# A change to a kernel

A Trainium2 kernel in raw Bass. Each change is traced through the code before it is run; then its result is given, and at the end why.

## The inputs

From the reference program:

~~~python
D_MODEL = 1024
BATCH = 1
SEQ = 512
DEPTH = 1
CHUNK = 128
RET_HEADS = 4
RET_DK = 128
RET_DV = 256
RET_QK_W = RET_HEADS * RET_DK
RET_V_W = RET_HEADS * RET_DV
SGU_GROUPS = 4
SGU_W = 1024
SGU_GW = SGU_W // SGU_GROUPS
D_FF = 2816
CONV_W = 3
ROPE_BASE = 10000.0
EPS = 1e-6
IN_SPLITS = (RET_QK_W, RET_QK_W, RET_V_W, RET_V_W, SGU_W, SGU_W, D_MODEL, D_MODEL)
IN_W = sum(IN_SPLITS)
HEAD_DIM = 64
A_HEADS = 8
A_KV_HEADS = 2
IDX_HEADS = 8
IDX_DIM = 64
TOPK_MAX = 256
B_HEADS = 8
B_KV_HEADS = 2
WINDOW = 128
Q_BLOCK = 128
D_FF_2 = 4 * D_MODEL
ROPE_THETA = 10000.0
RMS_EPS = 1e-6
LN_EPS = 1e-6
A_Q = A_HEADS * HEAD_DIM
A_KV = A_KV_HEADS * HEAD_DIM
IDX_Q = IDX_HEADS * IDX_DIM
B_Q = B_HEADS * HEAD_DIM
B_KV = B_KV_HEADS * HEAD_DIM
SPLIT_SIZES = (A_Q, A_KV, A_KV, IDX_Q, IDX_DIM, IDX_HEADS, B_Q, B_KV, B_KV, D_MODEL, D_MODEL)
D_IN = sum(SPLIT_SIZES)
_drawn_inputs = setup_inputs
def setup_inputs(seed=0):
    out = dict(first_inputs(seed))
    for name, value in second_inputs(seed + 1).items():
        if name != "x":
            out[name + "_2"] = value
    return out
def setup_inputs(seed=0):
    import zlib
    import numpy as np
    out = dict(_drawn_inputs(seed))
    spreads = {}
    factors = {'sgu_ln_b': 3.733,
     'b_spatial': 4.121,
     'conv_b': 3.042,
     'attn_norm_w_2': 8.0,
     'idx_k_norm_w_2': 8.0,
     'idx_k_norm_b_2': 8.0,
     'sinks_2': 41.012,
     'mlp_norm_w_2': 4.093,
     'final_norm_w_2': 8.05}
    for name, (base, spread) in spreads.items():
        noise = np.random.default_rng([zlib.crc32(name.encode()), seed]).standard_normal(out[name].shape)
        drawn = base * np.exp(spread * noise) if base else spread * noise
        out[name] = __import__('jax').numpy.asarray(drawn.astype(out[name].dtype))
    for name, factor in factors.items():
        out[name] = (out[name] * factor).astype(out[name].dtype)
    return out
~~~

## The kernel

This version passes the check below. Parts that the changes do not touch are left out, as marked.

~~~python
import concourse.bass as bass
from concourse import mybir
from contextlib import ExitStack
P = 128
D = 1024
# ... lines 6 to 11 stand in the diff
FB = FF // P
FF2 = 4096
HD = 64
# ... lines 15 to 18 left out
LOWEST = -3.0e38
# ... lines 20 to 33 left out
TILE = [0, 1, 2, 3, 3, 2, 1, 0]
# ... lines 35 to 49 left out
        step = []
# ... lines 51 to 67 left out
    for p, step in enumerate(ATTENTION):
# ... lines 69 to 75 left out
    return kind not in ("values", "sums", "o_split")
# ... lines 77 to 83 left out
TICKETS = [("h1", 8), ("qkvg", 8), ("conv_cols", 1), ("spatial_T", 1), ("vg", 12), ("qk_T", 8), ("g_end", 4), ("ret", 24), ("sv", 8),
           ("u", 8), ("o_T", 8), ("mix", 8), ("a_ret", 8), ("y_ret", 8), ("a_sgu", 8), ("y_sgu", 8),
           ("out1", 8), ("h2", 8), ("up1", 2 * FB), ("down1", 8), ("h3", 8),
           ("kv_iq", 4), ("iq_ik", 4), ("b_q", 4), ("b_kv_0", 2), ("i_T", 5), ("b_kv_1", 2),
           ("index1", 8), ("g_b_0", 1), ("index2", 8), ("g_b_1", 1), ("index3", 8), ("g_b_2", 1), ("b_T", 5),
# ... lines 89 to 95 stand in the diff
    at, out = 0, {}
    for name, n in parts:
# ... lines 98 to 100 left out
T0, N_TICKETS = starts(TICKETS)
# ... lines 102 to 116 left out
BANK = banks()
TURN = [BANK[:t].count(BANK[t]) for t in range(N_TICKETS)]
# ... lines 119 to 125 stand in the diff
    for phase, u in JOINT.items():
        slot[u], slot[u + 1] = (phase, 0), u % 2
        free[u], free[u + 1] = u - 1, u
        if phase in NEXT:
# ... lines 130 to 149 left out
    for phase, h in (("out1", "h2"), ("down1", "h3"), ("out2", "h4")):
        o, h, k = T0[phase], T0[h], T0["kv_iq"]
        after = [o, o + 1, o + 2, o + 3, o + 4, h, h + 1, o + 5, o + 6, h + 2, h + 3, o + 7]
# ... lines 153 to 159 left out
PRODUCTS = ("A11 B11", "A12 B21", "S1 T1", "S2 T2", "S4 B22", "S3 T3", "A22 T4")
LOADS = ("B11", "B21", "B12", "B22")
CHAIN = {0: "a", 1: "b", 2: "c", 3: "a", 4: "c", 5: "a", 6: "a"}
OPENS = (0, 1, 2)
TO_X = ((0, 0), (0, 0), (2, 1), (0, 1), (0, 1), (2, 1), (2, 0))
VECTOR_LOW = (2, 3, 5, 6)
# ... lines 166 to 168 left out
    up = [[("up", q, j) for j in range(4)] for q in range(FF2_Q)]
# ... lines 170 to 174 left out
STREAM = second_mlp()
AT = {step: v for v, step in enumerate(STREAM)}
RAW_SLOTS, W_SLOTS, A_SLOTS = 5, 3, 3
def low_count(v):
    by_vector = [kind == "down" and n in VECTOR_LOW for kind, _, n in STREAM]
    return by_vector[v], by_vector[:v + 1].count(by_vector[v])
def raw_places():
    free = [(None, s) for s in range(RAW_SLOTS)]
    place, turn, after, used = {}, {}, {}, [0] * RAW_SLOTS
    for v, (kind, q, j) in enumerate(STREAM):
# ... lines 185 to 194 left out
PLACE, RAW_TURN, RAW_AFTER = raw_places()
HELD = {"B11": "B11", "B21": "B21", "B12": "B12", "B22": "B22", "T1": "B11", "T2": "B11", "T3": "B12", "T4": "B21"}
TOKEN_SUMS = ("S3", "S1", "S2", "S4")
def tail_banks():
    out = []
    for kind, q, j in STREAM:
        for k in range(2):
            if kind == "up":
                out.append((2 + 2 * (j % 2) if q == 0 else 2 if j == 0 else 6 * (q % 2)) + k)
            else:
# ... lines 205 to 210 stand in the diff
    def up(self, instruction):
        instruction.then_inc(self.sem, 1)
        self.n += 1
    def wait(self):
        if self.n:
            self.engine.wait_ge(self.sem, self.n)
    def take(self, n=1):
        self.n += n
        self.engine.wait_ge(self.sem, self.n)
def two_blocks(nc: bass.Bass, a, out: bass.AP):
# ... lines 221 to 225 left out
    with ctx:
        BASE = (nc.sbuf_base + 31) // 32 * 32
        KB = 1024
        def at(name, shape, offset, dt=f32):
            return nc.alloc_sbuf_tensor_at(name, shape, dt, offset=int(BASE + offset))
# ... lines 231 to 233 left out
        h_added = at("h_added", [P, KT, S], 16 * KB)
        h_rows = at("h_rows", [P, KT, S], 32 * KB)
        raw = at("raw", [P, 2, UNIT], 48 * KB)
        w_hi = at("w_hi", [P, 2, UNIT], 64 * KB, f32r)
        w_lo = at("w_lo", [P, 2, UNIT], 80 * KB, f32r)
        gain = at("gain", [P, 2, D], 96 * KB)
# ... lines 240 to 246 left out
        A = small0 + 3776 + 832
        eps = cells[:, 0:1]
        rms = cells[:, 160:168]
        rstd = cells[:, 168:176]
        sq = cells[:, 4:8]
# ... lines 252 to 288 left out
        sgu_gate = at("sgu_gate", [P, KT, S], A)
# ... lines 290 to 298 stand in the diff
        ib = at("ib", [P, NT, IB_W], ib0)
# ... lines 300 to 338 left out
        a_hi = at("a_hi", [P, A_SLOTS, 4, S // 2], A + 64 * KB, f32r)
        a_lo = at("a_lo", [P, A_SLOTS, 4, S // 2], A + 76 * KB, f32r)
        s3 = at("s3", [P, 4, S // 2], 96 * KB)
        spare_at = {"out1": ((80, 88), (64, 72)), "down1": ((0, 8), (16, 24)), "out2": ((16, 24), (48, 56))}
# ... lines 343 to 348 stand in the diff
            return tail_raw[PLACE[kind, q, name]]
# ... lines 350 to 364 left out
        ps = ctx.enter_context(nc.psum_tensor("ps", [P, 8, S], f32))
        def sem(name):
            return ctx.enter_context(nc.semaphore(name))
# ... lines 368 to 372 left out
        hi_given = sem("hi_given")
        unit_split = sem("unit_split")
# ... lines 375 to 382 left out
        unit_started = sem("unit_started")
        psum_ready = sem("psum_ready")
        evacuated = [sem(f"evacuated{b}") for b in range(8)]
# ... lines 386 to 390 left out
        x_added = sem("x_added")
# ... lines 392 to 412 left out
        gated = sem("gated")
        f_hi_made = sem("f_hi_made")
        f_made = sem("f_made")
# ... lines 416 to 424 left out
        ri_made = sem("ri_made")
# ... lines 426 to 431 stand in the diff
        tail_started = sem("tail_started")
# ... lines 433 to 435 left out
        summed = {name: sem(f"summed_{name}") for name in ("T1", "T3", "T4")}
# ... lines 437 to 442 left out
        def bank(t):
            return ps[:, BANK[t], :]
        def await_psum(engine, t, i=0):
            engine.wait_ge(psum_ready, i * 8 + (ORDER[t] + 1))
        def await_evacuated(engine, t, i=0):
            engine.wait_ge(evacuated[BANK[t]], i + (TURN[t] + 1))
        def await_loaded(engine, kind, q, name):
            engine.wait_ge(tail_loaded[PLACE[kind, q, name]], 32 * RAW_TURN[kind, q, name])
        def await_sum(engine, q, name):
            if name == "T2":
                engine.wait_ge(t2_added, q + 1)
            else:
# ... lines 455 to 460 stand in the diff
        block = ctx.enter_context(nc.Block())
        @block.sync
        def _(sp):
            def load(u, src, k, i=0, per=0):
                if u >= 2 or per:
                    sp.wait_ge(unit_split, i * (2 * per) + 2 * (u - 1))
                if len(src.shape) == 4:
                    dst = raw[:, u % 2, :].rearrange("p (k h n) -> p k h n", k=k, h=2)
                    parts = [(dst[:, :, h, :], src[:, :, h, :]) for h in range(2)]
                else:
                    dst = raw[:, u % 2, 0:k * src.shape[2]].rearrange("p (k n) -> p k n", k=k)
                    parts = [(dst[:, h:h + k // 2, :], src[:, h:h + k // 2, :]) for h in (0, k // 2)]
                for h, (part, of) in enumerate(parts):
                    sp.dma_start(part, of).then_inc(raw_loaded[u % 2] if u or per else first_loaded[h], 16)
# ... lines 475 to 484 left out
            def rows(name):
                return a[name].rearrange("(k p) n -> p k n", p=P)
# ... lines 487 to 522 left out
            def long(phase, name, n, row0=0):
                w = rows(name)
                with sp.Fori(0, n // 2) as i:
                    for j in range(2):
                        load(U0[phase] + j, w[:, bass.ds(i * 4 + (row0 + 2 * j), 2), :], 2, i, 2)
                if n % 2:
                    load(U0[phase] + n - 1, w[:, row0 + 2 * n - 2:row0 + 2 * n, :], 2)
            long("out1", "w_out", 4)
            up = a["w_up"].rearrange("(k p) (h j n) -> p k h j n", p=P, h=2, n=P)
            with sp.Fori(0, FB // 2) as i:
# ... lines 533 to 539 stand in the diff
            load_wide2("kv_iq", IN2_AK)
            load_wide2("iq_ik", IN2_IQ2, IB_W)
            load_wide2("b_q", IN2_BQ)
# ... lines 543 to 589 left out
        def _(pool):
            def split(u, i=0, n=UNIT):
                s = u % 2
                hi, lo = slot_of(u)
                given = u in GIVEN
                if not given:
                    pool.wait_ge(raw_loaded[s], i * 32 + raw_count(u))
                    if u >= 2:
                        pool.wait_ge(unit_started, i * 2 + FREE[u])
                    nc.gpsimd.tensor_tensor(hi[:, 0:n], raw[:, s, 0:n], zero.broadcast_to([P, n]),
                                            ALU.add).then_inc(unit_hi, 1)
                pool.wait_ge(hi_given if given else unit_hi, i * 2 + hi_count(u))
                for half in range(2):
                    c = slice(half * n // 2, (half + 1) * n // 2)
                    nc.gpsimd.tensor_tensor(lo[:, c], raw[:, s, c], hi[:, c].bitcast(f32),
                                            ALU.subtract).then_inc(unit_split, 1)
            def split_all(u, end):
                if u % 2:
                    split(u)
                    u += 1
                with pool.Fori(0, (end - u) // 2) as i:
                    for s in range(2):
                        split(u + s, i)
                if (end - u) % 2:
                    split(end - 1)
# ... lines 615 to 617 left out
            pool.wait_ge(unit_split, 1)
            half = slice(UNIT // 2, UNIT)
            nc.gpsimd.tensor_tensor(w_lo[:, 0, half], raw[:, 0, half], w_hi[:, 0, half].bitcast(f32),
                                    ALU.subtract).then_inc(unit_split, 1)
            split(1)
# ... lines 623 to 630 stand in the diff
                split(u)
            def block(q, r, c):
                w_down2 = a["w_down2"].rearrange("(k p) n -> p k n", p=P)
                return w_down2[:, 8 * q + 4 * r:8 * q + 4 * r + 4, c * 512:c * 512 + 512]
            def sum_by_dma(q, name, addend):
                out = raw_part(q, name).rearrange("p (k n) -> p k n", k=4)
                for h in range(2):
                    half = slice(2 * h, 2 * h + 2)
                    pool.dma_start(out[:, half, :], addend[:, half, :], accum_op=ALU.add).then_inc(summed[name], 16)
# ... lines 640 to 659 left out
        def _(pe):
# ... lines 661 to 664 left out
            def three(dst, a_hi, a_lo, b_hi, b_lo, start, stop, onto=False):
                first = nc.tensor.matmul(dst, a_hi, b_hi, start=start, stop=False, skip_group_check=onto)
                nc.tensor.matmul(dst, a_hi, b_lo, start=False, stop=False, skip_group_check=onto)
                return first, nc.tensor.matmul(dst, a_lo, b_hi, start=False, stop=stop, skip_group_check=onto)
# ... lines 669 to 735 left out
            def unit_N(u, t, k, n, k0, start, stop, i=0, per=0, tiles=range(NT)):
                for tt in tiles:
                    if tt == tiles[0]:
                        hi, lo = weights(u, k, n, i, per, wait=tt == 0)
                    if start:
                        claim(t + tt, i)
                    tok = slice(tt * P, (tt + 1) * P)
                    for kk in range(k):
                        first, last = three(ps[:, BANK[t + tt], 0:n], hT_hi[:, k0 + kk, tok],
                                            hT_lo[:, k0 + kk, tok], hi[:, kk, :], lo[:, kk, :],
                                            start and kk == 0, stop and kk == k - 1)
                        if tt == 0 and kk == 0:
# ... lines 748 to 758 stand in the diff
                            claim(t + 2 * tt + half)
                        for kk in range(2):
                            cc = slice(half * 512, half * 512 + 512)
                            first, last = three(bank(t + 2 * tt + half), l_hi[:, k0 + kk, tok],
                                                l_lo[:, k0 + kk, tok], hi[:, kk, cc], lo[:, kk, cc],
                                                start and kk == 0, stop and kk == 1)
                            if tt == 0 and half == 0 and kk == 0:
                                first.then_inc(unit_started, 1)
                        if stop:
                            last.then_inc(psum_ready, 1)
            def last_two_L(u, t, k0, l_hi, l_lo, ready, phase):
# ... lines 770 to 772 left out
                for tt in range(NT):
                    tok = slice(tt * P, (tt + 1) * P)
                    for half in range(2):
                        cc = slice(half * 512, half * 512 + 512)
                        for kk in range(4):
                            hi, lo = both[kk // 2]
                            first, last = three(bank(t + 2 * tt + half), l_hi[:, k0 + kk, tok], l_lo[:, k0 + kk, tok],
                                                hi[:, kk % 2, cc], lo[:, kk % 2, cc], False, kk == 3)
                            if tt == 0 and half == 0 and kk % 2 == 0:
                                first.then_inc(unit_started, 1)
# ... lines 783 to 791 stand in the diff
                    for j in range(n - 2, n):
                        unit_L(U0[phase] + j, T0[phase], 2 * j, l_hi, l_lo, False, j == n - 1, ready)
            def transposes(t, blocks, width=P):
                claim(t)
                for n, src in enumerate(blocks):
                    k = src.shape[0]
                    last = nc.tensor.transpose(ps[:, BANK[t], n * width:n * width + width], src, ident[0:k, 0:k])
                last.then_inc(psum_ready, 1)
# ... lines 800 to 888 left out
            narrow("y_sgu", yT_hi, yT_lo, ready=lambda k: pe.wait_ge(lo_made, k + 1))
            long("out1", 4, mT_hi, mT_lo, ready=lambda k: pe.wait_ge(lo_made, KT + k + 1), after="h2")
# ... lines 891 to 894 left out
            with pe.Fori(1, FB // 4) as i:
                for j in range(4):
# ... lines 897 to 904 stand in the diff
                for t in range(base, base + n):
                    await_evacuated(pe, t)
# ... lines 907 to 1086 left out
        def _(act):
# ... lines 1088 to 1095 left out
            def give_hi(u, i=0, per=0, started=False, n=UNIT):
                s = u % 2
                act.wait_ge(raw_loaded[s], i * (16 * per) + raw_count(u))
                if started:
                    act.wait_ge(unit_started, FREE[u])
                nc.scalar.activation(slot_of(u)[0][:, 0:n], raw[:, s, 0:n], ACT.Copy).then_inc(hi_given, 1)
            def load_gain(n, src):
                act.dma_start(gain[:, n, :], src.partition_broadcast(P)).then_inc(gains_loaded, 16)
            def root_table():
                step.up(nc.scalar.activation(sq[:, 1:2], eps, ACT.Sqrt))
            def boundary(kind, tin, tout):
# ... lines 1107 to 1113 stand in the diff
                                                     ps[:, b:b + 2, :].rearrange("p b (k n) -> p (b k) n", k=4),
                                                     ACT.Square, accum_out=sq[:, 0:1]))
                        step.wait()
                        rms_out.up(nc.scalar.activation(rms[:, 2 * tt:2 * tt + 1], sq[:, 0:1], ACT.Sqrt,
                                                        bias=eps, scale=1.0 / D))
                    elif which == "B":
                        if kind == "plain":
                            for half in range(2):
                                await_evacuated(act, tin + 2 * tt + half)
# ... lines 1123 to 1234 left out
            for u in range(JOINT["out1"] + 1, U0["up1"] + 2):
                give_hi(u, started=True)
# ... lines 1237 to 1245 stand in the diff
                for c in range(2):
                    await_psum(act, t + c, i)
                    col = i * 4 + (j + c * FB)
# ... lines 1249 to 1274 stand in the diff
                evacuate(t, dst.rearrange("p (r g d) -> p g r d", r=4, g=2), ACT.Copy,
                         bank(t).rearrange("p (g r d) -> p g r d", g=2, r=4))
# ... lines 1277 to 1479 left out
        def _(dve):
            step = Count(dve, dve_step)
            rms_in = Count(dve, rms_made)
# ... lines 1483 to 1487 left out
            def boundary(kind, tin, tout, post, pre):
# ... lines 1489 to 1495 stand in the diff
                        for half in range(2):
                            t = tin + 2 * tt + half
                            V.scalar_tensor_tensor(h_added[:, 4 * half:4 * half + 4, tok],
# ... lines 1499 to 1501 left out
                                                   ALU.mult, ALU.mult).then_inc(evacuated[BANK[t]], 1)
                        for half in range(2):
                            await_evacuated(dve, tin + 2 * tt + half)
                        row = x[:, tt, :].rearrange("p (k n) -> p k n", k=KT)
# ... lines 1506 to 1731 left out
            gate_and_merge(T0["y_sgu"], sgu_gate, mT, mT, columns("a_sgu"), mT_hi, mT_lo, columns("y_ret"))
            dve.wait_ge(gains_loaded, 16 * 5)
# ... lines 1734 to 1740 stand in the diff
                    col = i * 4 + (j + c * FB)
                    dve.wait_ge(centre, i * 8 + (2 * j + c + 1))
                    V.scalar_tensor_tensor(tap[:, 1:S], ps[:, BANK[t + c], 0:S - 1], conv[:, 0, bass.ds(col, 1)],
                                           tap[:, 1:S], ALU.mult, ALU.add).then_inc(left, 1)
# ... lines 1745 to 1767 stand in the diff
            for tt in range(NT):
                await_evacuated(dve, T0["iq_ik"] + tt)
# ... lines 1770 to 1929 left out
            def take(v, k):
                kind, q, j = STREAM[v]
                e = 2 * v + k
                if kind == "up":
                    c = 2 * j + k
                    if q >= 2 and c == 0:
                        dve.wait_ge(a_lo_made, 7 * (q - 1))
                    dve.wait_ge(tail_ready, e + 1)
                    V.tensor_scalar(f2[q % 2][:, c, :], ps[:, TAIL_BANK[e], :], 0.0, None,
                                    ALU.max).then_inc(tail_taken, 1)
                else:
                    first, half = TO_X[j]
                    row = x[:, first + k, half * S:half * S + S]
                    dve.wait_ge(tail_taken, e)
                    dve.wait_ge(tail_ready, e + 1)
                    V.tensor_tensor(row, row, ps[:, TAIL_BANK[e], :],
                                    ALU.subtract if half else ALU.add).then_inc(tail_taken, 1)
# ... lines 1947 to 1950 left out
                V.tensor_tensor(out, out, raw_part(q, "B22"), ALU.add).then_inc(t2_added, 1)
# ... lines 1952 to 1957 left out
                    made = V.tensor_tensor(out, tokens_of(q, "A11"), tokens_of(q, "A21"), ALU.subtract)
# ... lines 1959 to 1961 left out
                    made = V.tensor_tensor(out, tokens_of(q, "A22"), out, ALU.subtract)
# ... lines 1963 to 1965 left out
                    made = V.scalar_tensor_tensor(out, tokens_of(q, "S1"), -1.0, out, ALU.mult, ALU.subtract)
# ... lines 1967 to 1969 left out
                    made = V.scalar_tensor_tensor(out, out, -1.0, tokens_of(q, "S2"), ALU.mult, ALU.subtract)
# ... lines 1971 to 2071 left out
~~~

## The check

Each version is built for the chip and then run in the instruction-level simulator with its race detector on. The run must end, and the outputs must be finite and agree with the reference within bounds. A version can fail by a data race, a semaphore race, a deadlock, NaN or inf, wrong values, a read of memory that it has not written, or a refusal by the build. The simulator fills memory that was never written with NaN and refuses most reads of bytes that still belong to an earlier tile. The race detector takes semaphore waits and drains, with what follows from them, as order. Queue order serves between TensorE's matmuls and transposes, except in the row-tile case below; on another engine it does not order a compute instruction's write after an earlier compute instruction's read, whatever the distance. It also counts as data races, when nothing orders them, two engines on one PSUM bank and 32-partition quadrant, reads included; two matmuls from different row tiles of one tiling mode into one bank and quadrant; and two Pool instructions in which different Q7 cores both read or both write the same 16 partitions, the cores being counted from each operand's start partition. A wait on an engine's compute instruction covers its earlier compute instructions. Most reads of SBUF or PSUM bytes last written under another tensor's name are refused, padding included.

## Change 1, to the kernel above

~~~diff
--- before.py
+++ after.py
@@ -6,6 +6,8 @@
 S = 512
 NT = S // P
 KT = D // P
+SETS = 2
+FS = SETS * 8
 RET_H, RET_DK, RET_DV = 4, 128, 256
 SGU_G = 4
 FF = 2816
@@ -89,7 +91,7 @@
            ("g_b_3", 5), ("a_q", 4), ("g_a", GA_IN), ("attention", len(TICKETED)), ("y_a", 8),
            ("out2", 8), ("h4", 8), ("up2", 4)]
 UNITS = [("qkvg", 12), ("sv", 4), ("u", 4), ("a_ret", 4), ("y_ret", 4), ("a_sgu", 4), ("y_sgu", 4),
-         ("out1", 4), ("up1", FB), ("down1", FB // 2), ("kv_iq", 2), ("iq_ik", 2), ("b_q", 2),
+         ("out1", 4), ("up1", FB), ("down1", (FB - FS) // 2), ("kv_iq", 2), ("iq_ik", 2), ("b_q", 2),
          ("b_kv", 1), ("g_b", 4), ("a_q", 2), ("g_a", 4), ("y_b", 2), ("y_a", 2), ("out2", 4),
          ("up2", 2)]
 def starts(parts):
@@ -119,7 +121,7 @@
 U0, N_UNITS = starts(UNITS)
 UNIT = 2048
 GIVEN = [0, *range(U0["out1"], N_UNITS)]
-JOINT = {phase: U0[phase] + n - 2 for phase, n in (("out1", 4), ("down1", FB // 2), ("out2", 4))}
+JOINT = {phase: U0[phase] + n - 2 for phase, n in (("out1", 4), ("down1", (FB - FS) // 2), ("out2", 4))}
 NEXT = {"out1": "up1", "down1": "kv_iq", "out2": "up2"}
 def slot_tables():
     slot, free = {u: u % 2 for u in range(N_UNITS)}, {u: u for u in range(N_UNITS)}
@@ -205,6 +207,21 @@
                 out.append({"a": 6 * (q % 2), "b": 2, "c": 4}[CHAIN[j]] + k)
     return out
 TAIL_BANK = tail_banks()
+SET_N = 7 * SETS
+SET_RAW = ({"B11": 2, "B21": 3, "B22": 0, "B12": 1}, {"B11": 0, "B21": 2, "B22": 1, "B12": 3})
+SET_LOADS = ("B11", "B21", "B22", "B12")
+SET_W = (2, 0, 1, 2, 0, 1, 2, 0, 1, 2, 1, 0, 2, 1)
+FREED_BY = {3: "B11", 4: "B22", 5: "B12", 6: "B21"}
+COPIED = tuple((0, n) for n in (0, 2, 3, 6))
+def set_bank(e):
+    q, n = divmod(e // 2, 7)
+    return BANK[T0["down1"] + {"a": 4 + 2 * q, "b": 0, "c": 2}[CHAIN[n]] + e % 2]
+def set_low(v):
+    by_vector = [w % 7 in VECTOR_LOW for w in range(SET_N)]
+    return by_vector[v], by_vector[:v + 1].count(by_vector[v])
+def set_taken(e):
+    by_copy = [divmod(f // 2, 7) in COPIED for f in range(2 * SET_N)]
+    return by_copy[e], by_copy[:e + 1].count(by_copy[e])
 class Count:
     def __init__(self, engine, sem):
         self.engine, self.sem, self.n = engine, sem, 0
@@ -290,9 +307,15 @@
         tables0 = A + 101728 - 4 * (STRIP + NT * 3 * RET_DK // 2)
         distance = at("distance", [P, STRIP], tables0)
         rope1 = at("rope1", [P, NT, 3, RET_DK // 2], tables0 + 4 * STRIP)
-        f_hi = at("f_hi", [P, FB, S], A, f32r)
-        f_lo = at("f_lo", [P, FB, S], A + 44 * KB, f32r)
-        taps = at("taps", [P, 2, 2, S], A + 88 * KB)
+        f = at("f", [P, FS, S], A)
+        f_hi = at("f_hi", [P, FB - FS, S], A + 32 * KB, f32r)
+        f_lo = at("f_lo", [P, FB - FS, S], A + 44 * KB, f32r)
+        taps = at("taps", [P, 2, 2, S], A + 56 * KB)
+        set_s3 = at("set_s3", [P, 4, S // 2], A + 56 * KB)
+        set_w3 = [at(f"set_{part}3", [P, UNIT], A + k * KB, f32r) for part, k in (("hi", 64), ("lo", 72))]
+        set_raw23 = [at(f"set_raw{n}", [P, UNIT], A + (64 + 8 * n) * KB) for n in (2, 3)]
+        set_a = [[at(f"set_{part}_{n}", [P, 4, S // 2], k * KB + 4 * KB * m, f32r) for m, part in enumerate(("a_hi", "a_lo"))]
+                 for n, k in enumerate((96, 32, 40))]
         ib0 = A + 8 * KB
         B2 = ib0 + 4 * NT * IB_W
         kn = at("kn", [P, NT, S], A)
@@ -343,6 +366,24 @@
         spare = {(phase, n): [at(f"{part}_{phase}_{n}", [P, UNIT], A + k * KB, f32r)
                               for part, k in zip(("spare_hi", "spare_lo"), pair)]
                  for phase, pairs in spare_at.items() for n, pair in enumerate(pairs)}
+        set_raw = [raw[:, U0["down1"] % 2, :], raw[:, 1 - U0["down1"] % 2, :]] + [tile[:, :] for tile in set_raw23]
+        def set_raw_of(v):
+            return set_raw[SET_RAW[v // 7][HELD[PRODUCTS[v % 7].split()[1]]]]
+        def set_slot(v):
+            s = (U0["down1"] + SET_W[v]) % 2
+            return (set_w3[0][:, :], set_w3[1][:, :]) if SET_W[v] == 2 else (w_hi[:, s, :], w_lo[:, s, :])
+        def set_tokens(q, name):
+            if name == "S3":
+                return set_s3[:, :, :]
+            k, t = {"A11": (0, 0), "S2": (0, 0), "A12": (1, 0), "S4": (1, 0), "A21": (0, 1), "S1": (0, 1),
+                    "A22": (1, 1)}[name]
+            return f[:, 8 * q + 4 * k:8 * q + 4 * k + 4, t * S // 2:(t + 1) * S // 2]
+        def set_row(e):
+            first, half = TO_X[e // 2 % 7]
+            tt = first + e % 2
+            return h_added[:, 4 * half:4 * half + 4, tt * P:(tt + 1) * P], half
+        def set_psum(e):
+            return ps[:, set_bank(e), :].rearrange("p (k n) -> p k n", k=4)
         def tail_raw_of(v):
             kind, q, j = STREAM[v]
             name = j if kind == "up" else HELD[PRODUCTS[j].split()[1]]
@@ -426,6 +467,18 @@
         o_made = sem("o_made")
         oTa_made = sem("oTa_made")
         values_made = [sem(f"values_made{g}") for g in range(KV_HEADS)]
+        set_loaded = [sem(f"set_loaded{s}") for s in range(4)]
+        set_hi = sem("set_hi")
+        set_lows = [sem("set_low_pool"), sem("set_low_dve")]
+        set_started = sem("set_started")
+        set_ready = sem("set_ready")
+        set_added = sem("set_added")
+        set_copied = sem("set_copied")
+        set_t2 = sem("set_t2")
+        set_summed = {name: sem(f"set_summed_{name}") for name in ("T1", "T3", "T4")}
+        set_tokens_added = sem("set_tokens_added")
+        set_a_hi = sem("set_a_hi")
+        set_a_lo = sem("set_a_lo")
         tail_loaded = [sem(f"tail_loaded{s}") for s in range(RAW_SLOTS)]
         tail_hi = sem("tail_hi")
         tail_low = [sem("tail_low_pool"), sem("tail_low_dve")]
@@ -455,6 +508,20 @@
                 engine.wait_ge(summed[name], 32 * (q + 1))
         def raw_part(q, name):
             return tail_raw[PLACE["down", q, HELD[name]]]
+        def await_set_loaded(engine, q, name):
+            slot = SET_RAW[q][name]
+            engine.wait_ge(set_loaded[slot], 32 * (q + 1))
+        def await_set_low(engine, v):
+            by_vector, n = set_low(v)
+            engine.wait_ge(set_lows[by_vector], n)
+        def await_set_sum(engine, q, name):
+            if name == "T2":
+                engine.wait_ge(set_t2, q + 1)
+            else:
+                engine.wait_ge(set_summed[name], 32 * (q + 1))
+        def await_set_taken(engine, e):
+            by_copy, n = set_taken(e)
+            engine.wait_ge(set_copied if by_copy else set_added, n)
         def await_low(engine, v):
             by_vector, n = low_count(v)
             engine.wait_ge(tail_low[by_vector], n)
@@ -533,7 +600,35 @@
                 for j in range(2):
                     blocks = up[:, :, :, bass.ds(i * 2 + j, 1), :].rearrange("p k h a n -> p k h (a n)")
                     load(U0["up1"] + j, blocks, KT, i, 2)
-            long("down1", "w_down", FB // 2)
+            w_down = rows("w_down")
+            for q in range(SETS):
+                for name in SET_LOADS:
+                    slot = SET_RAW[q][name]
+                    if q:
+                        n = next(n for n, held in FREED_BY.items() if SET_RAW[q - 1][held] == slot)
+                        await_set_low(sp, 7 * (q - 1) + n)
+                        if n == 3:
+                            await_set_sum(sp, q - 1, "T4")
+                        elif n == 4:
+                            await_set_sum(sp, q - 1, "T2")
+                    elif slot < 2:
+                        sp.wait_ge(unit_split, 2 * (U0["down1"] - 1 + slot))
+                    else:
+                        sp.wait_ge(unit_started, U0["down1"] - 2)
+                    r, c = int(name[1]) - 1, int(name[2]) - 1
+                    dst = set_raw[slot].rearrange("p (k n) -> p k n", k=4)
+                    k0 = 8 * q + 4 * r
+                    for h in range(2):
+                        sp.dma_start(dst[:, 2 * h:2 * h + 2, :], w_down[:, k0 + 2 * h:k0 + 2 * h + 2, c * 512:c * 512 + 512]
+                                     ).then_inc(set_loaded[slot], 16)
+            for j in range((FB - FS) // 2):
+                if j == 0:
+                    await_set_low(sp, 7 * (SETS - 1) + 3)
+                    await_set_sum(sp, SETS - 1, "T4")
+                elif j == 1:
+                    await_set_low(sp, 7 * (SETS - 1) + 4)
+                    await_set_sum(sp, SETS - 1, "T2")
+                load(U0["down1"] + j, w_down[:, FS + 2 * j:FS + 2 * j + 2, :], 2)
             def load_wide2(phase, c, n=512):
                 for h, src in enumerate(wide("w_in2", c, n)):
                     load(U0[phase] + h, src, 4)
@@ -623,8 +718,37 @@
             split_all(2, U0["out1"])
             for u in range(U0["out1"], U0["up1"]):
                 split(u)
-            split_all(U0["up1"] + 2, JOINT["down1"])
-            for u in range(JOINT["down1"], U0["kv_iq"]):
+            split_all(U0["up1"] + 2, U0["down1"])
+            def set_sum(q, name, addend):
+                out = set_raw[SET_RAW[q][HELD[name]]].rearrange("p (k n) -> p k n", k=4)
+                for h in range(2):
+                    half = slice(2 * h, 2 * h + 2)
+                    pool.dma_start(out[:, half, :], addend[:, half, :], accum_op=ALU.add).then_inc(set_summed[name], 16)
+            def set_block(q, r, c):
+                w_down = a["w_down"].rearrange("(k p) n -> p k n", p=P)
+                return w_down[:, 8 * q + 4 * r:8 * q + 4 * r + 4, c * 512:c * 512 + 512]
+            for v in range(SET_N):
+                q, n = divmod(v, 7)
+                if n == 1:
+                    await_set_loaded(pool, q, "B11")
+                    await_set_low(pool, 7 * q)
+                    set_sum(q, "T1", set_block(q, 0, 1))
+                elif n == 2:
+                    await_set_loaded(pool, q, "B12")
+                    set_sum(q, "T3", set_block(q, 1, 1))
+                elif n == 4:
+                    await_set_low(pool, 7 * q + 1)
+                    await_set_sum(pool, q, "T2")
+                    set_sum(q, "T4", set_raw[SET_RAW[q]["B11"]].rearrange("p (k n) -> p k n", k=4))
+                if set_low(v)[0]:
+                    continue
+                hi, lo = set_slot(v)
+                pool.wait_ge(set_hi, v + 1)
+                for half in range(2):
+                    c = slice(half * UNIT // 2, (half + 1) * UNIT // 2)
+                    made = nc.gpsimd.tensor_tensor(lo[:, c], set_raw_of(v)[:, c], hi[:, c].bitcast(f32), ALU.subtract)
+                made.then_inc(set_lows[0], 1)
+            for u in range(U0["down1"], U0["kv_iq"]):
                 split(u)
             split_all(U0["g_b"] + 2, U0["out2"])
             for u in range(U0["out2"], U0["up2"]):
@@ -748,11 +872,13 @@
                             first.then_inc(unit_started, 1)
                     if stop:
                         last.then_inc(psum_ready, 1)
-            def unit_L(u, t, k0, l_hi, l_lo, start, stop, ready):
+            def unit_L(u, t, k0, l_hi, l_lo, start, stop, ready, free=None):
                 hi, lo = weights(u, 2, D)
                 for kk in range(2):
                     ready(k0 + kk)
                 for tt in range(NT):
+                    if free:
+                        free(tt)
                     tok = slice(tt * P, (tt + 1) * P)
                     for half in range(2):
                         if start:
@@ -783,9 +909,9 @@
                         last.then_inc(psum_ready, 1)
                         if phase and half == 0 and tt >= 2:
                             h_transposes(phase, tt - 2)
-            def long(phase, n, l_hi, l_lo, ready, after=None):
+            def long(phase, n, l_hi, l_lo, ready, after=None, free=None):
                 for j in range(n - 2):
-                    unit_L(U0[phase] + j, T0[phase], 2 * j, l_hi, l_lo, j == 0, False, ready)
+                    unit_L(U0[phase] + j, T0[phase], 2 * j, l_hi, l_lo, j == 0, False, ready, free if j == 0 else None)
                 if phase in JOINT:
                     last_two_L(U0[phase] + n - 2, T0[phase], 2 * n - 4, l_hi, l_lo, ready, after)
                 else:
@@ -897,8 +1023,34 @@
                     unit_T(u + j, t + 2 * j, KT, 256, hT_hi, hT_lo, i, 4)
             for j in range(FB // 4 * 4, FB):
                 unit_T(u + j, t + 2 * j, KT, 256, hT_hi, hT_lo)
-            long("down1", FB // 2, f_hi, f_lo, ready=lambda k: pe.wait_ge(f_made, k + 1),
-                 after="h3")
+            def set_product(v):
+                n = v % 7
+                hi, lo = [w.rearrange("p (k n) -> p k n", k=4) for w in set_slot(v)]
+                l_hi, l_lo = set_a[v % 3]
+                await_set_low(pe, v)
+                pe.wait_ge(set_a_lo, v + 1)
+                for t in range(2):
+                    b = set_bank(2 * v + t)
+                    used = [e for e in range(2 * v + t) if set_bank(e) == b]
+                    if used:
+                        await_set_taken(pe, used[-1])
+                    else:
+                        pe.wait_ge(evacuated[b], BANK[:T0["down1"]].count(b))
+                    tok = slice(t * P, (t + 1) * P)
+                    for kk in range(4):
+                        first, last = three(ps[:, b, :], l_hi[:, kk, tok], l_lo[:, kk, tok], hi[:, kk, :], lo[:, kk, :],
+                                            n in OPENS and kk == 0, kk == 3, n not in OPENS)
+                        if t == 0 and kk == 0:
+                            first.then_inc(set_started, 1)
+                    last.then_inc(set_ready, 1)
+            for at_v in range(SET_N):
+                set_product(at_v)
+            def set_free(tt):
+                e = 2 * SET_N - 1 if tt == NT - 1 else 2 * SET_N - 3
+                if tt in (0, NT - 1):
+                    await_set_taken(pe, e)
+            long("down1", (FB - FS) // 2, f_hi, f_lo, ready=lambda k: pe.wait_ge(f_made, FS + k + 1),
+                 after="h3", free=set_free)
             def head_pairs(src, tt, t):
                 transposes(t, [src[:, tt, r * P:(r + 1) * P] for r in range(4)])
             def await_tickets(base, n):
@@ -1107,7 +1259,15 @@
                 for which, tt in STEPS:
                     tok = slice(tt * P, (tt + 1) * P)
                     rms_out.wait()
-                    if which == "A" and kind == "norm":
+                    if which == "A" and kind == "summed":
+                        for half in range(2):
+                            await_evacuated(act, tin + 2 * tt + half)
+                        step.up(nc.scalar.activation(h_rows[:, :, tok], h_added[:, :, tok], ACT.Square,
+                                                     accum_out=sq[:, 0:1]))
+                        step.wait()
+                        rms_out.up(nc.scalar.activation(rms[:, 2 * tt:2 * tt + 1], sq[:, 0:1], ACT.Sqrt,
+                                                        bias=eps, scale=1.0 / D))
+                    elif which == "A" and kind == "norm":
                         b = BANK[tin + 2 * tt]
                         await_psum(act, tin + 2 * tt + 1)
                         step.up(nc.scalar.activation(h_added[:, :, tok],
@@ -1237,9 +1397,7 @@
             boundary("norm", T0["out1"], T0["h2"])
             give_hi(U0["up1"] + 2, started=True)
             await_evacuated(act, T0["h2"] + 7)
-            load_gain(0, a["g_post_ffn"])
-            load_gain(1, a["attn_norm"])
-            def up_unit(j, i=0):
+            def up_centre(j, i=0):
                 t = T0["up1"] + 2 * j
                 if j >= 2 or not isinstance(i, int):
                     act.wait_ge(f_made, i * 4 + (j - 1))
@@ -1249,26 +1407,91 @@
                     nc.scalar.activation(taps[:, j % 2, c, :], bank(t + c), ACT.Identity,
                                          bias=conv[:, 3, bass.ds(col, 1)],
                                          scale=conv[:, 1, bass.ds(col, 1)]).then_inc(centre, 1)
-                if j or not isinstance(i, int):
-                    give_hi(U0["up1"] + j + 2, i, 4)
-                await_evacuated(act, t, i)
+            def up_gelu(j, i=0):
+                await_evacuated(act, T0["up1"] + 2 * j, i)
                 nc.scalar.activation(taps[:, j % 2, 0, :], taps[:, j % 2, 0, :],
                                      ACT.Gelu_apprx_tanh).then_inc(gelu_made, 1)
-                act.wait_ge(gated, i * 4 + (j + 1))
-                nc.scalar.activation(f_hi[:, bass.ds(i * 4 + j, 1), :], taps[:, j % 2, 0:1, :],
+            def up_high(j):
+                act.wait_ge(gated, j - FS + 1)
+                nc.scalar.activation(f_hi[:, j - FS:j - FS + 1, :], taps[:, j % 2, 0:1, :],
                                      ACT.Copy).then_inc(f_hi_made, 1)
+            def set_high(v):
+                q, n = divmod(v, 7)
+                w = PRODUCTS[n].split()[1]
+                if w[0] == "B":
+                    await_set_loaded(act, q, w)
+                else:
+                    await_set_sum(act, q, w)
+                if v == 0:
+                    act.wait_ge(unit_started, U0["up1"] + 4)
+                elif v == 1:
+                    act.wait_ge(unit_started, U0["down1"])
+                elif v == 2:
+                    act.wait_ge(set_started, 1)
+                else:
+                    act.wait_ge(set_started, max(w for w in range(v) if SET_W[w] == SET_W[v]) + 2)
+                nc.scalar.activation(set_slot(v)[0], set_raw_of(v), ACT.Copy).then_inc(set_hi, 1)
+            def set_token_high(v):
+                q, n = divmod(v, 7)
+                name = PRODUCTS[n].split()[0]
+                if name[0] == "A":
+                    act.wait_ge(f_made, 8 * q + (4 if name == "A11" else 8))
+                else:
+                    act.wait_ge(set_tokens_added, 4 * q + TOKEN_SUMS.index(name) + 1)
+                if v >= 3:
+                    act.wait_ge(set_started, v - 1)
+                elif v:
+                    act.wait_ge(set_started, 1)
+                nc.scalar.activation(set_a[v % 3][0][:, :, :], set_tokens(q, name), ACT.Copy).then_inc(set_a_hi, 1)
+            def set_copy(e):
+                if divmod(e // 2, 7) in COPIED:
+                    act.wait_ge(set_ready, e + 1)
+                    row, half = set_row(e)
+                    nc.scalar.activation(row, set_psum(e), ACT.Copy, scale=-1.0 if half else 1.0).then_inc(set_copied, 1)
             for j in range(4):
-                up_unit(j)
-            with act.Fori(1, FB // 4) as i:
+                up_centre(j)
+                if j:
+                    give_hi(U0["up1"] + j + 2)
+                up_gelu(j)
+            with act.Fori(1, FS // 4) as i:
                 for j in range(4):
-                    up_unit(j, i)
-            for j in range(FB // 4 * 4, FB):
-                up_unit(j)
-            for u in range(U0["down1"] + 2, U0["kv_iq"] + 2):
+                    up_centre(j, i)
+                    give_hi(U0["up1"] + j + 2, i, 4)
+                    up_gelu(j, i)
+            for j in range(FS, FB - 1):
+                up_centre(j)
+                if j < FB - 2:
+                    give_hi(U0["up1"] + j + 2)
+                up_gelu(j)
+                up_high(j)
+                if j == FB - 3:
+                    set_high(0)
+                    set_token_high(0)
+            set_high(1)
+            set_token_high(1)
+            for at_v in range(SET_N):
+                if at_v:
+                    set_copy(2 * at_v - 1)
+                if at_v + 2 < SET_N:
+                    set_token_high(at_v + 2)
+                    set_high(at_v + 2)
+                set_copy(2 * at_v)
+                if at_v == 1:
+                    up_centre(FB - 1)
+                elif at_v == 3:
+                    up_gelu(FB - 1)
+                elif at_v == 5:
+                    up_high(FB - 1)
+                elif at_v == SET_N - 2:
+                    give_hi(U0["down1"], started=True)
+            act.wait_ge(set_started, SET_N)
+            load_gain(0, a["g_post_ffn"])
+            load_gain(1, a["attn_norm"])
+            for u in range(U0["down1"] + 1, U0["kv_iq"] + 2):
                 if u == U0["kv_iq"]:
                     root_table()
                 give_hi(u, started=True)
-            boundary("norm", T0["down1"], T0["h3"])
+            boundary("summed", T0["down1"], T0["h3"])
             for n, name in enumerate(("ik_norm_w", "ik_norm_b")):
                 act.dma_start(ik_gain[:, n, :], a[name].partition_broadcast(P)).then_inc(ik_gain_loaded, 16)
             def evacuate_pairs(t, dst):
@@ -1489,7 +1712,26 @@
                 for which, tt in STEPS:
                     c = 2 * tt + (which == "B")
                     tok = slice(tt * P, (tt + 1) * P)
-                    if which == "A" and kind == "norm":
+                    if which == "A" and kind == "summed":
+                        for half in range(2):
+                            t = tin + 2 * tt + half
+                            row = h_added[:, 4 * half:4 * half + 4, tok]
+                            await_psum(dve, t)
+                            V.tensor_tensor(row, row, bank(t).rearrange("p (k n) -> p k n", k=4),
+                                            ALU.add).then_inc(evacuated[BANK[t]], 1)
+                        rms_in.take()
+                        step.up(V.reciprocal(rstd[:, c:c + 1], rms[:, c:c + 1]))
+                        step.wait()
+                        for half in range(2):
+                            await_evacuated(dve, tin + 2 * tt + half)
+                        added = h_added[:, :, tok]
+                        step.up(V.scalar_tensor_tensor(added, added, rstd[:, c:c + 1],
+                                                       gain[:, post, :].rearrange("p (k n) -> p k n", k=KT),
+                                                       ALU.mult, ALU.mult))
+                        step.wait()
+                        row = x[:, tt, :].rearrange("p (k n) -> p k n", k=KT)
+                        V.tensor_tensor(row, row, added, ALU.add).then_inc(x_added, 1)
+                    elif which == "A" and kind == "norm":
                         rms_in.take()
                         step.up(V.reciprocal(rstd[:, c:c + 1], rms[:, c:c + 1]))
                         step.wait()
@@ -1734,7 +1976,7 @@
             low(U0["up1"])
             low(U0["up1"] + 1)
             boundary("norm", T0["out1"], T0["h2"], 0, 1)
-            def up_unit(j, i=0):
+            def up_taps(j, i=0):
                 t = T0["up1"] + 2 * j
                 for c in range(2):
                     tap = taps[:, j % 2, c, :]
@@ -1745,23 +1987,97 @@
                     dve.wait_ge(left, i * 8 + (2 * j + c + 1))
                     V.scalar_tensor_tensor(tap[:, 0:S - 1], ps[:, BANK[t + c], 1:S], conv[:, 2, bass.ds(col, 1)],
                                            tap[:, 0:S - 1], ALU.mult, ALU.add).then_inc(evacuated[BANK[t + c]], 1)
+            def up_gate(j, i=0, kept=True):
                 dve.wait_ge(gelu_made, i * 4 + (j + 1))
-                await_evacuated(dve, t + 1, i)
-                V.tensor_tensor(taps[:, j % 2, 0, :], taps[:, j % 2, 0, :], taps[:, j % 2, 1, :],
-                                ALU.mult).then_inc(gated, 1)
-                dve.wait_ge(f_hi_made, i * 4 + (j + 1))
-                at_ = bass.ds(i * 4 + j, 1)
-                V.tensor_tensor(f_lo[:, at_, :], taps[:, j % 2, 0:1, :], f_hi[:, at_, :].bitcast(f32),
-                                ALU.subtract).then_inc(f_made, 1)
-            with dve.Fori(0, FB // 4) as i:
+                await_evacuated(dve, T0["up1"] + 2 * j + 1, i)
+                pair = [taps[:, j % 2, c:c + 1, :] for c in range(2)]
+                if kept:
+                    V.tensor_tensor(f[:, bass.ds(i * 4 + j, 1), :], pair[0], pair[1], ALU.mult).then_inc(f_made, 1)
+                else:
+                    V.tensor_tensor(pair[0], pair[0], pair[1], ALU.mult).then_inc(gated, 1)
+            def up_low(j):
+                dve.wait_ge(f_hi_made, j - FS + 1)
+                V.tensor_tensor(f_lo[:, j - FS:j - FS + 1, :], taps[:, j % 2, 0:1, :],
+                                f_hi[:, j - FS:j - FS + 1, :].bitcast(f32), ALU.subtract).then_inc(f_made, 1)
+            def set_take(e):
+                if divmod(e // 2, 7) not in COPIED:
+                    row, half = set_row(e)
+                    first = [w for w in range(e) if TO_X[w // 2 % 7] == TO_X[e // 2 % 7] and w % 2 == e % 2]
+                    if first:
+                        await_set_taken(dve, first[-1])
+                    dve.wait_ge(set_ready, e + 1)
+                    V.tensor_tensor(row, row, set_psum(e), ALU.subtract if half else ALU.add).then_inc(set_added, 1)
+            def set_weight_sum(q):
+                out = set_raw[SET_RAW[q]["B11"]]
+                await_set_loaded(dve, q, "B22")
+                await_set_low(dve, 7 * q + 2)
+                V.tensor_tensor(out, out, set_raw[SET_RAW[q]["B22"]], ALU.add).then_inc(set_t2, 1)
+            def set_token_sum(q, name):
+                out = set_tokens(q, name)
+                if name == "S3":
+                    dve.wait_ge(f_made, FB - 1)
+                    if q:
+                        dve.wait_ge(set_a_lo, 7 * (q - 1) + 6)
+                    made = V.tensor_tensor(out, set_tokens(q, "A11"), set_tokens(q, "A21"), ALU.subtract)
+                elif name == "S1":
+                    dve.wait_ge(set_tokens_added, 4 * q + 1)
+                    made = V.tensor_tensor(out, set_tokens(q, "A22"), out, ALU.subtract)
+                elif name == "S2":
+                    dve.wait_ge(set_tokens_added, 4 * q + 2)
+                    dve.wait_ge(set_a_lo, 7 * q + 1)
+                    made = V.scalar_tensor_tensor(out, set_tokens(q, "S1"), -1.0, out, ALU.mult, ALU.subtract)
+                else:
+                    dve.wait_ge(set_tokens_added, 4 * q + 3)
+                    dve.wait_ge(set_a_lo, 7 * q + 2)
+                    made = V.scalar_tensor_tensor(out, out, -1.0, set_tokens(q, "S2"), ALU.mult, ALU.subtract)
+                made.then_inc(set_tokens_added, 1)
+            def set_token_low(v):
+                l_hi, l_lo = set_a[v % 3]
+                dve.wait_ge(set_a_hi, v + 1)
+                V.tensor_tensor(l_lo[:, :, :], set_tokens(v // 7, PRODUCTS[v % 7].split()[0]),
+                                l_hi[:, :, :].bitcast(f32), ALU.subtract).then_inc(set_a_lo, 1)
+            def set_weight_low(v):
+                hi, lo = set_slot(v)
+                dve.wait_ge(set_hi, v + 1)
+                V.tensor_tensor(lo, set_raw_of(v), hi.bitcast(f32), ALU.subtract).then_inc(set_lows[1], 1)
+            with dve.Fori(0, FS // 4) as i:
                 for j in range(4):
-                    up_unit(j, i)
-            for j in range(FB // 4 * 4, FB):
-                up_unit(j)
+                    up_taps(j, i)
+                    up_gate(j, i)
+            for j in range(FS, FB - 1):
+                up_taps(j)
+                up_gate(j, kept=False)
+                up_low(j)
+            set_token_low(0)
+            set_token_sum(0, "S3")
+            set_token_sum(0, "S1")
+            set_token_low(1)
+            for at_v in range(SET_N):
+                q, n = divmod(at_v, 7)
+                if at_v:
+                    set_take(2 * at_v - 1)
+                if n < 2:
+                    set_token_sum(q, TOKEN_SUMS[2 + n])
+                if n >= 5 and q + 1 < SETS:
+                    set_token_sum(q + 1, TOKEN_SUMS[n - 5])
+                if n == 1:
+                    set_weight_sum(q)
+                if at_v + 2 < SET_N:
+                    set_token_low(at_v + 2)
+                    if set_low(at_v + 2)[0]:
+                        set_weight_low(at_v + 2)
+                set_take(2 * at_v)
+                if at_v == 2:
+                    up_taps(FB - 1)
+                elif at_v == 4:
+                    up_gate(FB - 1, kept=False)
+                elif at_v == 6:
+                    up_low(FB - 1)
+            set_take(2 * SET_N - 1)
             dve.wait_ge(gains_loaded, 16 * 7)
             low(U0["kv_iq"])
             low(U0["kv_iq"] + 1)
-            boundary("norm", T0["down1"], T0["h3"], 0, 1)
+            boundary("summed", T0["down1"], T0["h3"], 0, 1)
             for h in range(2):
                 low(U0["iq_ik"] + h, 4 * IB_W)
             low(U0["b_q"])
~~~

### Trace

1. The hunks, in order:
   - Constants: `SETS = 2`, `FS = 16`. `UNITS` gives down1 `(FB - FS) // 2` = 3 units, and `JOINT` follows.
   - Tables: `SET_RAW`, `SET_W`, `COPIED`, `set_bank`, `set_low`, `set_taken`.
   - SBUF: `f`, shrunk `f_hi`/`f_lo`, moved `taps`, and new `set_s3`, `set_w3`, `set_raw23`, `set_a`.
   - New `set_*` semaphores and await helpers.
   - sync: block loads into four raw slots, then three ordinary units.
   - Pool: accumulating DMAs and low parts, then `split`.
   - PE: `set_product` 14 times, then `long` with `free`.
   - ScalarE: the `summed` boundary, `up_*` pieces, `set_high`, `set_token_high`, `set_copy`, and an early `give_hi(U0["down1"])`.
   - VectorE: the `summed` boundary, sums, lows and takes.

2. Unit numbers. qkvg has 12 units and six phases of 4 follow, so out1 starts at 36. up1 is 40..61, down1 is 62..64 and kv_iq starts at 65. The old kv_iq was 73, also odd. `JOINT["down1"]` = 63, so unit 63 takes spare 0 and unit 64 takes slot 63 % 2 = 1. Unit 62 keeps the default `u % 2` = 0.

3. Layout from A, in KB: `f` 0..32, `f_hi` 32..44, `f_lo` 44..56, `taps` 56..64, `set_w3` 64..80, `set_raw23` 80..96. `set_s3` covers 56..60, which is `taps` slot 0. Does S3 overwrite a live tap? `dve.wait_ge(f_made, FB - 1)` is 21, so j = 20 has finished with slot 0, while the delayed j = 21 uses slot 1 at 60..64. That overlap is ordered.

4. The down1 spares lie on `f`, at 0..32. `give_hi(63)` comes after `act.wait_ge(set_started, SET_N)`. Product 13 had to wait for `set_a_lo` 14, so every token read is over by then.

5. Counts. `f_made` gets 16 from `up_gate` and 6 from `up_low`, making 22. PE waits for `FS + k + 1`, at most 22. `gated` and `f_hi_made` reach 6. The up1 `give_hi` calls stop at j = 19, which is unit 61, so none is skipped.

6. Raw slots at q = 0. Slot 0 waits for `unit_split` 122 (units 0..60) and slot 1 for 124 (units 0..61). Slots 2 and 3 wait for `unit_started` 60, long after the out1 spares. For unit 62, sync waits for the low of product 10 (S2 T2) and for T4, the last readers of the B11 slot. The raw side closes.

7. Weight slots for the products: `SET_W = (2, 0, 1, 2, 0, 1, 2, 0, 1, 2, 1, 0, 2, 1)`, with physical slot `(62 + SET_W[v]) % 2` for 0 and 1.
   - v = 0 takes the third pair.
   - v = 1 takes `w_hi[:, 0]` after `unit_started` 62. Unit 61 has then started, and unit 60 is finished.
   - v = 2 takes slot 1 after `set_started` 1.
   - v = 3 waits for 0 + 2 = 2; v = 10 for 8 + 2 = 10; v = 12 for 9 + 2 = 11; v = 13 for 10 + 2 = 12.
   - The rule is that product w is finished once product w + 1 has started. The Trainium skill's TensorE page says matmuls start and complete in program order, so this rule holds.

8. Could v = 10 deadlock? ScalarE at `at_v` = 8 waits for product 9 to start. Product 9's high, token high and lows are issued at `at_v` = 7, and its bank pair (chain c) was last taken from product 4. The wait can be met.

9. Token slots. `set_token_high(v)` waits for v - 1, so product v - 2 has started and product v - 3 is finished. v = 13 waits for 12. This is safe.

10. The early `give_hi(U0["down1"], started=True)` stands at `at_v == SET_N - 2`, which is 12. It writes `slot_of(62)[0]`, `w_hi[:, 0, :]`. Which product last read that slot? `SET_W[11]` = 0, so it is product 11 (q = 1, n = 4, S4 B22). Its release, by the rule of step 7, is `set_started` 13.

11. What has ScalarE waited for by then?
    - At `at_v` = 11, `set_token_high(13)` waits for `set_started` 12, and `set_high(13)` waits for T4 and for 12.
    - At `at_v` = 12, `set_copy(23)` and `set_copy(24)` belong to q = 1, absent from `COPIED`, so they emit nothing. No token or weight high is issued, since 12 + 2 is not below 14.
    - `give_hi` waits for `raw_loaded[0]` and `unit_started` at `FREE[62]`.
    - `set_started` 12 is `first.then_inc(set_started, 1)` on product 11's first matmul. That product has 24 matmuls, all reading this slot's high or low half, and 23 follow.

12. Does `FREE[62]` close it? The default is 62. `set_product` never increments `unit_started`; units 0..61 give 62, and the next increment is unit 62's own, which needs this very write. No usable value can name product 11's end. Part of `slot_tables` is left out, but this bound does not depend on it, and slot 0 agrees with units 63 and 64 in step 2.

13. Does the raw load order it indirectly? For unit 62 sync waits for `set_low(10)`, T4 of q = 1 and `unit_split` 122. `set_weight_low(10)` is issued by VectorE at `at_v` = 8, after `set_take(15)`. T4 depends on `set_low(8)` and on T2, also made at `at_v` = 8. None waits for `set_ready` 24 or `set_started` 13. The load may usually be slow enough to hide the overlap, but that is time, not order.

14. The low half has the same gap. The following `split(62)` on Pool waits only for `hi_given` before writing `w_lo[:, 0, :]`. Pool's last product work is v = 11, whose low is made before product 11 runs, so nothing there covers the reads either.

15. Remaining places, briefly. `set_free` waits for take 25 before tt = 0 and for take 27 before tt = 3, guarding accumulator rows that `summed` later updates. ScalarE reloads `gain` after `set_started` 14; slot 0 of `set_a` lies there and was last used by product 12, which is finished by then. Operands stay on legal engines: Pool touches SBUF only, and the accumulating DMAs are issued by Pool, as the Trainium skill's DMA page requires.

16. Forecast: the printed waits leave ScalarE's write of unit 62's high part unordered with product 11's remaining reads of `w_hi[:, 0]`, on every schedule as far as waits go. No deadlock or unwritten read was found ahead of it. The expected failure is a data race in SBUF. The remaining doubt lies in the omitted slot table lines.

Verdict before the run: it fails with a data race (chance of passing: 12 in 100).

### Result

The version failed with a data race.

~~~text
RaceCondition: Single-core race (core 0)
WRITE(w_hi_55) without proper synchronization with prior op READ(w_hi_55) which is PE instruction #3608, but this WRITE is only synchronized with PE instructions through #3594.
Prior Instruction I-4332 :  PE Matmult out=[dt.float32@ps_set+512:[[4096, 128], [1, 512]]] in=[dt.float32r@w_hi_55_set:[[4096, 128], [1, 512]], dt.float32r@set_a_lo_2_107_set+128:[[1024, 128], [1, 128]]] start_tensor_calc=False stop_tensor_calc=False tile_size=(128, 128) tile_position=(0, 0) 
Current Instruction I-9204 : ACT Activation wait:S[unit_started]>=62 out=[dt.float32r@w_hi_55_set:[[4096, 128], [1, 2048]]] in=[dt.float32@raw_54_set:[[4096, 128], [1, 2048]], 0, 1, 0] func=ActivationFunctionType.Copy  update:S[hi_given]++1
~~~

## Trying a fix

Steps 10 to 12 found this. `w_hi_55` is unit 62's slot; the write carries `unit_started` 62, and PE #3608 is 14 past the covered #3594, fitting product 11's fifteenth matmul. ScalarE must await `set_started` 13; waiting there also covers step 14 through `hi_given`.

~~~diff
--- before.py
+++ after.py
@@ -1484,4 +1484,5 @@
                     up_high(FB - 1)
                 elif at_v == SET_N - 2:
+                    act.wait_ge(set_started, SET_N - 1)
                     give_hi(U0["down1"], started=True)
             act.wait_ge(set_started, SET_N)
~~~

Count 13 comes from product 12's first matmul, which follows all of product 11's reads of both halves. ScalarE issued the highs of products 12 and 13 at `at_v` 10 and 11, and VectorE alone takes their banks, so the new wait should not deadlock. Units 63 and 64 already follow `set_started` 14. The main doubt is a later fault in the `summed` boundary, which the first failure could have hidden. Chance of passing: 83 in 100.

The patched version passed the check.

The pass confirms that the race is gone, that no deadlock came of the new wait, and that the `summed` boundary hid no fault in the simulator; the patched version was not run on a chip. The patch cures the fault. It gives up the unsafe overlap with product 11 and also orders the write after product 12's first matmul, which reads the third weight pair. So 13 was not the only count that serves: `set_ready` 24, raised by product 11's last matmul, would cover the same reads without waiting for product 12. Moving `give_hi` below `act.wait_ge(set_started, SET_N)` would also serve, but would order it after product 12 too.

## Why change 1 failed

The rule comes from the code and the check: a write into a reused slot must be ordered after the slot's last read, by waits or drains, or by what follows from them. Before the change a `unit_started` wait would have sufficed for unit 62, because its slot's earlier readers were ordinary units, which raise that count; the products raise `set_started` and `set_ready`, never `unit_started`.

The Trainium skill's architecture page says engines run independently and unsynchronised access is a real hazard, so a chip can multiply by unit 62's weights. How often was not measured; the load may arrive late enough to hide it.

The trace in hindsight. The forecast was right, by the real cause. Steps 10 to 12 decided it.

Step 15 gives only part of what `set_free` does in "guarding accumulator rows that `summed` later updates". Directly it guards the PSUM banks that down1 overwrites: take 25 before tt = 0, take 27 before tt = 3, whose two banks products 12 and 13 used. The rows follow from it, since `summed` waits for `psum_ready` of matmuls issued after those waits.

Step 12 bounded `FREE[62]` without the left-out part of `slot_tables`; the printed `unit_started>=62` and the write to `w_hi_55_set` with no offset settle both `FREE[62]` and the slot. Step 13's point that the load does not order the write after product 11's reads is borne out by the message.

To carry over. When a new phase borrows weight slots and counts its use on its own semaphore, check that the next ordinary write into each slot is ordered after the last borrower's final read, by a wait on that semaphore or through other waits. A count raised by a product's first matmul covers that matmul and the products before it, not the rest of its own reads.
